# A change to a kernel

A Trainium2 kernel in raw Bass. Each change is traced through the code before it is run; then its result is given, and at the end why.

## The inputs

From the reference program:

~~~python
D_MODEL = 2048
BATCH = 1
SEQ = 256
DEPTH = 1
CTX_LEN = 256
GRID_W = 64
EPS = 1e-6
N_MOD = 6
CONV_DIM = 2048
CONV_WIDTH = 31
DN_HEADS = 16
DN_DK = 128
DN_DV = 128
DN_QK = DN_HEADS * DN_DK
DN_V = DN_HEADS * DN_DV
SHORT_CONV = 5
CHUNK = 64
PEER_HEADS = 8
PEER_KEYS = 128
PEER_EXPERTS = PEER_KEYS * PEER_KEYS
PEER_QDIM = 256
PEER_HALF = PEER_QDIM // 2
PEER_TOPK = 16
PEER_BLOCK = 128
COL_GLU = 2 * CONV_DIM
COL_QKV = 2 * DN_QK + DN_V
COL_Z = DN_V
COL_AB = 4 * DN_HEADS
COL_BR = 2 * D_MODEL
IN_COLS = COL_GLU + COL_QKV + COL_Z + COL_AB + COL_BR
BRANCH_WIDTH = 1024
N_BRANCH = 3
A_HEADS = 8
A_KEY = 128
A_VAL = BRANCH_WIDTH // A_HEADS
A_FDIM = A_HEADS * A_KEY
A_CHUNK = 64
B_HEADS = 8
B_HDIM = BRANCH_WIDTH // B_HEADS
B_CONV = 4
B_C = 8.0
C_HDIM = 64
C_HEADS = BRANCH_WIDTH // C_HDIM
C_GROUPS = 2
C_STATE = 128
C_CONV = 4
C_CHUNK = 128
C_CONV_DIM = BRANCH_WIDTH + 2 * C_GROUPS * C_STATE
IN_COLS_2 = sum(SPLITS)
_first_inputs = second_inputs
def setup_inputs(seed=0):
    out = dict(first_inputs(seed))
    for name, value in second_inputs(seed + 1).items():
        if name != "x":
            out[name + "_2"] = value
    return out
def setup_inputs(seed=0):
    import zlib
    import numpy as np
    out = dict(_drawn_inputs(seed))
    spreads = {}
    factors = {'conv_b': 3.73,
     'conv_ln_g': 2.973,
     'conv_ln_b': 5.666,
     'dn_norm_g': 3.004,
     'ssd_d_2': 28.961}
    for name, (base, spread) in spreads.items():
        noise = np.random.default_rng([zlib.crc32(name.encode()), seed]).standard_normal(out[name].shape)
        drawn = base * np.exp(spread * noise) if base else spread * noise
        out[name] = jnp.asarray(drawn.astype(out[name].dtype))
    for name, factor in factors.items():
        out[name] = (out[name] * factor).astype(out[name].dtype)
    return out
~~~

## The kernel

This version passes the check below. Parts that the changes do not touch are left out, as marked.

~~~python
import concourse.bass as bass
from concourse import mybir
from contextlib import ExitStack
P = 128
D = 2048
KT = D // P
L = 256
EPS = 1e-6
SLOTS = 4
HEADS = 16
SHORT = 5
WIDTH = 31
# ... lines 13 to 31 left out
def flat(ap):
    return ap.rearrange("p s c -> p (s c)")
class Core:
# ... lines 35 to 37 left out
        sem = lambda name: ctx.enter_context(nc.semaphore(name))
        at = -(-nc.sbuf_base // 32) * 32
# ... lines 40 to 47 left out
        self.mod_x, self.mod_c = sb("mod_x", [P, 96]), sb("mod_c", [P, 32])
        self.gain1, self.gain2 = sb("gain1", [P, 32]), sb("gain2", [P, 16])
        self.eps, self.neg_a = sb("eps", [P, 2]), sb("neg_a", [P, 1])
        self.gst = sb("gst", [P, 4, 2])[:]
        self.norm_cols = sb("norm_cols", [P, 48])
        self.ps = [ctx.enter_context(nc.psum_tensor(f"bank{b}", [P, 512], F32)) for b in range(8)]
# ... lines 54 to 59 left out
        self.tile_done, self.tile_out = sem("tile_done"), sem("tile_out")
        self.tokens_in, self.taps_in, self.eps_set = sem("tokens_in"), sem("taps_in"), sem("eps_set")
        self.raw_loaded = [sem(f"weights_in_raw{r}") for r in range(2)]
        self.hi_done, self.lo_done, self.half_done = sem("weights_hi"), sem("weights_lo"), sem("half_multiplied")
# ... lines 64 to 73 left out
    def sem(self, stage, name):
        if stage not in self.stage_sems:
            taken = self.stage_sems[stage] = []
            def finish():
                self.nc.clear_and_free_semaphores(taken)
                self.nc.all_engine_barrier()
            stage.callback(finish)
        self.stage_sems[stage].append(self.nc.alloc_semaphore(name))
        return self.stage_sems[stage][-1]
    def t(self, slot, n):
        return self.arena[:, slot:slot + n, :]
    def r(self, slot, n):
        return self.rounded[slot // 4][:, slot % 4:slot % 4 + n, :]
# ... lines 87 to 156 left out
        def evacuate(eng):
            with eng.Fori(0, groups) as g:
                for r in range(SLOTS):
                    eng.wait_ge(k.tile_done, g * SLOTS + (s0 + r + 1))
                    evac(eng, g * SLOTS + r, k.ps[r][:, 0:n]).then_inc(k.tile_out, 1)
# ... lines 162 to 230 left out
        sem = k.raw_loaded[r] if following is None else k.slot_loaded[r]
# ... lines 232 to 297 left out
def first_stage(k, w, following, side_sync):
# ... lines 299 to 305 left out
    RING = 6
# ... lines 307 to 309 left out
    piece = lambda n: flat(k.t(96 + 8 * (n % RING), 8))
# ... lines 311 to 316 left out
    both = k.silu_c[:].rearrange("p (b t) -> p t b", b=2)
# ... lines 318 to 320 left out
    with ExitStack() as stage:
        sem = lambda n: k.sem(stage, f"first_{n}")
# ... lines 323 to 326 left out
        squared, added, summed, root, inverse, normed = (sem(n) for n in (
# ... lines 328 to 411 left out
        def _(act):
# ... lines 413 to 421 left out
            def context(t):
                act.activation(tile(48, t), tokens(t)[:, L:2 * L], ACT.Identity, bias=k.mod_c[:, t:t + 1],
                               scale=k.gain1[:, KT + t:KT + t + 1]).then_inc(c_done, 1)
            def evacuate(j):
                act.wait_ge(k.half_done, 2 * (s + j + 1))
                act.wait_ge(c_done, j // 2 + 1)
                act.activation(tile(GATE, j), k.ps[j % 4][:, 0:L], ACT.Sigmoid).then_inc(k.tile_out, 1)
# ... lines 429 to 446 left out
            for t in range(KT):
                act.wait_ge(normed, t + 1)
                act.activation(k.r(HI + t, 1)[:, 0, :], tokens(t)[:, 0:L], ACT.Identity, bias=k.mod_x[:, t:t + 1],
                               scale=k.gain1[:, t:t + 1]).then_inc(h_high, 1)
# ... lines 451 to 534 left out
def grid_conv_side(k):
# ... lines 536 to 539 left out
    piece = lambda p: flat(k.t(160 + 8 * (p % 2), 8))
    sums = [flat(k.t(176 + 2 * a, 2)) for a in range(2)]
# ... lines 542 to 608 left out
        at = COL_AT["b_mod"][0] + 32
# ... lines 610 to 621 left out
def channel_norm(k, name, tile, tiles, per_sum, n, scale, bias, tmp0, before=None, after=None, beside=None):
    nc = k.nc
    tmp = lambda r: k.t(tmp0 + 2 * r, 2).rearrange("p s c -> p (s c)")[:, 0:n]
    sums = 4 // per_sum
    bank = (lambda r: k.ps[r]) if per_sum == 1 else (lambda r: k.ps[0])
    nafter = 2 if after is not None else 1
    with ExitStack() as stage:
        sem = lambda s: k.sem(stage, f"{name}_{s}")
        activated, squared, summed, root, inverse, scaled = (sem(s) for s in (
# ... lines 631 to 661 left out
        def _(act):
            with act.Fori(0, tiles // 4) as g:
# ... lines 664 to 666 left out
                for r in range(sums):
                    act.wait_ge(summed, g * sums + (r + 1))
                    act.activation(tmp(r), bank(r * per_sum)[:, 0:n], ACT.Sqrt, bias=bias,
                                   scale=scale).then_inc(root, 1)
# ... lines 671 to 699 left out
def query_stage(k, w, hi, lo, w_next):
# ... lines 701 to 708 left out
    with ExitStack() as stage:
        sem = lambda n: k.sem(stage, f"query_{n}")
        summed, meaned, centred, squared, added, step, silued = (sem(n) for n in (
# ... lines 712 to 752 left out
            def evacuate(j):
                act.wait_ge(k.half_done, 2 * (s + j + 1))
                act.copy(k.t(160 + j, 1)[:, 0, :], k.ps[j % 4][:, 0:L]).then_inc(k.tile_out, 1)
# ... lines 756 to 803 left out
def conv_stage(k, w, following3, scratch):
# ... lines 805 to 820 left out
    with ExitStack() as stage:
        sem = lambda n: k.sem(stage, f"conv_{n}")
# ... lines 823 to 826 left out
        sq_done, summed, pick_set, split_high, split_low = (sem(n) for n in (
            "squared", "summed", "pick_set", "split_high", "split_low"))
        root, inverse, norm_out = ([sem(f"{n}_{m}") for m in ("keys", "queries")] for n in ("root", "inverse", "norm_out"))
# ... lines 830 to 902 left out
        def _(pe):
            def sums(first, last):
                for n in range(first, last):
                    if n == 0:
                        pe.wait_ge(pick_set, 2)
                    pe.wait_ge(sq_done, n + 1)
                    h, out = (n, k.ps[7][0:HEADS, :]) if n < HEADS else (n - HEADS, k.ps[4][0:HEADS, 0:L])
                    pe.matmul(out, one_row(h), flat(square(n)), start=(h == 0), stop=(h == HEADS - 1)).then_inc(summed, 1)
# ... lines 911 to 957 left out
        def _(act):
            def evacuate(j):
                act.wait_ge(tile_ready, j + 1)
                act.copy(k.t(64 + j, 1)[:, 0, :], k.ps[j % 4][:, 0:L]).then_inc(tile_kept, 1)
# ... lines 962 to 976 left out
            for t in range(KT):
                act.wait_ge(ln_scaled, t + 1)
                act.activation(x(t), x(t), ACT.Silu, bias=k.col("ln_b")[:, t:t + 1],
                               scale=k.col("ln_g")[:, t:t + 1]).then_inc(ln_done, 1)
# ... lines 981 to 1119 left out
        at = slice(32 * b, 32 * b + 32)
# ... lines 1121 to 1135 left out
def delta_prepare(k, w, hi, lo, slot_of, following3, scratch):
# ... lines 1137 to 1162 left out
    with ExitStack() as stage:
        sem = lambda n: k.sem(stage, f"prep_{n}")
# ... lines 1165 to 1262 left out
        def _(act):
# ... lines 1264 to 1268 left out
            def evacuate(j):
                act.wait_ge(k.half_done, 2 * (s + j + 1))
                if j == 0:
                    act.wait_ge(k.spilled, 80)
                if j == 24:
                    act.wait_ge(k.last_spilled, 16)
                if j == 32:
                    for b in range(2):
                        act.wait_ge(m_out[b], 16 * HEADS // 2)
                        act.wait_ge(aq_out[b], 16 * HEADS // 2)
                act.activation(k.t(slot_of(j), 1)[:, 0, :], k.ps[j % 4][:, 0:L],
                               ACT.Sigmoid if j >= 32 else ACT.Copy).then_inc(k.tile_out, 1)
            def gates(q):
                act.wait_ge(k.tile_out, e0 + 4 * q + 4)
# ... lines 1283 to 1295 left out
            def differences(h, d):
# ... lines 1297 to 1299 left out
                for c in range(CHUNKS):
                    ins = act.activation(e[h % 2][:, d, c, :], grow[h % 2][:, d, c, :], ACT.Relu,
                                         bias=percol(k.gsum, h, c, d), scale=-1.0)
                if d == 1:
                    ins.then_inc(relu_done, 1)
            def decays(h, d):
                act.wait_ge(relu_done, h + 1)
                for c in range(CHUNKS):
                    ins = act.activation(e[h % 2][:, d, c, :], e[h % 2][:, d, c, :], ACT.Exp,
                                         bias=lnbeta(h, c, d), scale=-1.0)
# ... lines 1310 to 1362 left out
        def _(dve):
            def low(j, q):
                dve.wait_ge(k.hi_done, 2 * (s + j) + q + 1)
                dve.tensor_tensor(k.staged(1, q), k.raw(j % 2)[:, q * 1024:(q + 1) * 1024], k.staged(0, q),
                                  ALU.subtract).then_inc(k.lo_done, 1)
            def differences(h):
# ... lines 1369 to 1371 left out
                for d in range(2):
                    ins = dve.tensor_tensor(e[h % 2][:, d], gsum4[:, :, d, h:h + 1].broadcast_to([P, CHUNKS, P]),
                                            grow[h % 2][:, d], ALU.subtract)
                ins.then_inc(diff_done, 1)
            def matrices(h):
# ... lines 1377 to 1380 left out
                kk = k.ps[4 + h % 2][:].unsqueeze(1).broadcast_to([P, 2, 512])
                dve.scalar_tensor_tensor(out=wide(m_[h % 2]), in0=kk, scalar=-1.0, in1=wide(e[h % 2]), op0=ALU.mult,
                                         op1=ALU.mult).then_inc(n_done, 1)
            def attention(h):
                dve.wait_ge(eg_done, h + 1)
                q = query(h).rearrange("p c t -> p (c t)").unsqueeze(1).broadcast_to([P, 2, L])
                qk = k.ps[6 + h % 2][:, 0:L].unsqueeze(1).broadcast_to([P, 2, L])
# ... lines 1388 to 1395 left out
            def substitute():
                for n in range(4):
                    v = blk[n % 2].rearrange("p (i j) -> p i j", j=32)
                    dve.wait_ge(zeroed, n + 1)
                    for i in range(30):
# ... lines 1401 to 1406 left out
                        dve.tensor_tensor(p, v[:, r, t:t + 1].broadcast_to([P, nr, ncol]),
                                          v[:, t:t + 1, c].broadcast_to([P, nr, ncol]), ALU.mult).then_inc(sub_step, 1)
# ... lines 1409 to 1445 left out
def delta_scan(k, y_slot, gate_slot, z_slot, hi_slot, lo_slot, scratch):
    nc = k.nc
    four = lambda ap: ap.rearrange("p (c t) -> p c t", t=P)
    both = lambda ap: ap.rearrange("p (d c t) -> p d c t", d=2, t=P)
    flat4 = lambda ap: ap.rearrange("p c t -> p (c t)")
    at = lambda slot, n: flat(k.t(slot, n))
# ... lines 1452 to 1456 left out
    USES = 10
# ... lines 1458 to 1467 left out
    bank = lambda b: four(k.ps[b][:])
    S, O = (0, 1), (2, 3)
    o = lambda h: k.t(lo_slot + h, 1)[:, 0, :]
    square, root = k.t(194, 1)[:, 0, :], k.t(195, 1)[:, 0, :]
    W0, W1, X5, T0, T1, Y5, Z5, X6, N, Z6 = range(10)
    sums = lambda h: k.ps[4 + (USES * (h + 1) + (N if h + 1 < HEADS else W0)) % 4][:, 0:L]
# ... lines 1474 to 1479 left out
    col = lambda ap, h, d: ap.rearrange("p (c d h) -> p c d h", c=CHUNKS, d=2)[:, :, d, h:h + 1].broadcast_to([P, CHUNKS, P])
# ... lines 1481 to 1483 left out
    with ExitStack() as stage:
        sem = lambda n: k.sem(stage, f"dn_{n}")
# ... lines 1486 to 1490 left out
        tr_ready, ksc_done, kneg_done, vtok_done, w_ready, o_ready, o_kept, gated = (sem(n) for n in (
            "turned", "k_scaled", "k_negated", "v_kept", "w_ready", "o_ready", "o_kept", "gated"))
        squared, summed, rooted, inverted, o_gated, normed, o_high, o_low = (sem(n) for n in (
# ... lines 1494 to 1568 left out
        def _(pe):
# ... lines 1570 to 1676 left out
            def norm_sums(h):
                pe.wait_ge(squared, h + 1)
# ... lines 1679 to 1682 left out
                pe.matmul(sums(h), k.ones[:], square, start=True, stop=True).then_inc(summed, 1)
# ... lines 1684 to 1716 left out
        def _(act):
            def vnew(h, s):
                for d in range(2):
                    act.wait_ge(new_ready[d], 4 * h + s + 1)
                    act.copy(vn[d], bank(S[d])[:, 1, :]).then_inc(vn_done[d], 1)
            def values(n):
# ... lines 1723 to 1726 left out
                act.copy(vtok[n % 2], ahead(n, T1)).then_inc(vtok_done, 1)
            def x5_out(n):
# ... lines 1729 to 1731 left out
                act.copy(x5, ahead(n, X5)).then_inc(x5_kept, 1)
            def x6_out(n):
# ... lines 1734 to 1736 left out
                act.copy(x6, ahead(n, X6)).then_inc(x6_kept, 1)
            def z5_out(n):
# ... lines 1739 to 1743 left out
                for b in (0, 2):
                    act.copy(invt[n % 2][quarter(b), 0, :, quarter(b + 1)], z[quarter(b), :, quarter(b + 1)])
                act.copy(r6[quarter(2), :, quarter(3)], z[quarter(2), :, quarter(3)]).then_inc(z5_kept[0], 1)
            def z6_out(n):
                act.wait_ge(z6_ready, n + 1)
                act.copy(invt[n % 2][LOW, 0, :, HIGH], ahead(n, Z6)[LOW, :, HIGH]).then_inc(z6_kept[0], 1)
            def squares(h):
                act.wait_ge(o_kept, 2 * (h + 1))
                if h > 0:
                    act.wait_ge(summed, h)
                act.activation(square, o(h), ACT.Square).then_inc(squared, 1)
            def roots(h):
                act.wait_ge(summed, h + 1)
                if h > 0:
                    act.wait_ge(normed, h)
                act.activation(root, sums(h), ACT.Sqrt, bias=k.eps[:, 0:1], scale=1.0 / P).then_inc(rooted, 1)
            def high(h):
                act.wait_ge(normed, h + 1)
                act.activation(k.r(hi_slot + h, 1)[:, 0, :], o(h), ACT.Copy).then_inc(o_high, 1)
# ... lines 1763 to 1793 left out
        def _(dve):
            def scaled(n, dst, table, done):
# ... lines 1796 to 1843 left out
            def inverse(h):
                dve.wait_ge(rooted, h + 1)
                dve.reciprocal(root, root).then_inc(inverted, 1)
            def gate(h):
                dve.wait_ge(squared, h + 1)
                dve.scalar_tensor_tensor(out=o(h), in0=o(h), scalar=k.col("dn_g"), in1=k.t(z_slot + h, 1)[:, 0, :],
                                         op0=ALU.mult, op1=ALU.mult).then_inc(o_gated, 1)
            def normalize(h):
                dve.wait_ge(inverted, h + 1)
                dve.wait_ge(o_gated, h + 1)
                dve.tensor_tensor(o(h), o(h), root, ALU.mult).then_inc(normed, 1)
            def low(h):
                dve.wait_ge(o_high, h + 1)
                dve.tensor_tensor(k.r(lo_slot + h, 1)[:, 0, :], o(h), k.r(hi_slot + h, 1)[:, 0, :],
                                  ALU.subtract).then_inc(o_low, 1)
# ... lines 1859 to 1863 left out
            scaled(0, kneg, k.negegc, kneg_done)
            scaled(0, ksc[0], k.kdec, ksc_done)
            for h in range(HEADS):
# ... lines 1867 to 1873 left out
                if n < HEADS:
                    scaled(n, ksc[n % 2], k.kdec, ksc_done)
                new_state(h, 1)
                if n < HEADS:
                    y5_out(n)
                    scaled(n, kneg, k.negegc, kneg_done)
# ... lines 1880 to 1888 left out
                if 1 <= h < 5:
                    q = h - 1
                    if q == 0:
                        dve.wait_ge(y_in, 16)
                    dve.tensor_tensor(k.t(y_slot + 4 * q, 4), k.t(y_slot + 4 * q, 4), k.t(gate_slot + 4 * q, 4),
                                      ALU.mult).then_inc(gated, 1)
            normalize(HEADS - 2)
            gate(HEADS - 1)
            low(HEADS - 2)
            inverse(HEADS - 1)
            normalize(HEADS - 1)
            low(HEADS - 1)
def elementwise(k, name, ops):
    with ExitStack() as stage:
        finished = k.sem(stage, f"{name}_finished")
        block = stage.enter_context(k.nc.Block())
        @block.vector
        def _(dve):
            for op in ops:
                op(dve).then_inc(finished, 1)
def output_stage(k, weights, o_hi, o_lo, br_slot, y_slot, x_slot, following3, x_saved):
    nc = k.nc
    s, e0 = k.raws, k.evacs
    tiles = 48
    halves = 2 * tiles
    w = lambda j: weights[j // 16][j % 16]
# ... lines 1915 to 1925 stand in the diff
            sp.dma_start(k.t(x_slot, 16), k.i["x"]).then_inc(x_in, 16)
            for j in range(2, tiles):
                sp.wait_ge(k.lo_done, 2 * (s + j - 2) + 2)
                sp.dma_start(k.raw(j % 2), w(j)).then_inc(k.raw_loaded[j % 2], 16)
                if j in (36, 38, 40, 42):
                    c = (j - 36) * 2
                    sp.wait_ge(x_done, KT)
                    sp.dma_start(x_saved[:, c:c + 4], k.t(X1 + c, 4)).then_inc(k.saved, 16)
                if j == 43:
                    sp.wait_ge(k.half_done, 2 * (s + 32))
                    sp.dma_start(flat(k.t(KEYS, 8)), k.i["peer_keys"]).then_inc(k.keys_in, 16)
                    sp.dma_start(k.iota, k.i["cst"][:, 256 + 16 * P:256 + 17 * P]).then_inc(k.keys_in, 16)
            load_next(k, sp, None, following3, s + tiles)
            sp.wait_ge(k.saved, 64)
        @block.tensor
        def _(pe):
            def sums(m):
                pe.wait_ge(squared, m + 1)
                for tt in range(2):
                    mm = pe.matmul(k.ps[4 + tt][:, 0:1], tile(SQ, m % 4)[:, tt * P:(tt + 1) * P], k.ones[:, 0:1],
                                   start=(m == 0), stop=(m == KT - 1))
                mm.then_inc(summed, 1)
            def spread_row():
                pe.wait_ge(inverted, 1)
                for tt in range(2):
                    mm = pe.matmul(k.ps[6][:, tt * P:(tt + 1) * P], inverse[:, tt:tt + 1].broadcast_to([P, P]), k.ident[:],
                                   start=True, stop=True)
# ... lines 1953 to 1982 stand in the diff
                if q == 0:
                    act.wait_ge(k.raw_loaded[j % 2], 16 * ((s + j) // 2) + 16)
                act.wait_ge(k.half_done, 2 * (s + j) + q - 1)
                act.activation(k.staged(0, q), k.raw(j % 2)[:, q * 1024:(q + 1) * 1024], ACT.Copy).then_inc(k.hi_done, 1)
            def merged_high(m):
                act.wait_ge(merged, m + 1)
                act.activation(k.r(M_HI + m, 1), k.t(M_LO + m, 1), ACT.Copy).then_inc(m_high, 1)
            def square(m):
                act.wait_ge(x_done, m + 1)
# ... lines 1992 to 2023 stand in the diff
            def low(j, q):
                dve.wait_ge(k.hi_done, 2 * (s + j) + q + 1)
                dve.tensor_tensor(k.staged(1, q), k.raw(j % 2)[:, q * 1024:(q + 1) * 1024], k.staged(0, q),
                                  ALU.subtract).then_inc(k.lo_done, 1)
            def merge(m):
                dve.wait_ge(k.half_done, 2 * (s + m + 1))
                dve.tensor_tensor(tile(br_slot, m), k.ps[m % 4][:, 0:L], tile(br_slot, m), ALU.mult).then_inc(k.tile_out, 1)
                dve.wait_ge(k.tile_out, e0 + m + 1)
                dve.tensor_tensor(tile(br_slot, m), tile(br_slot, m), tile(y_slot, m), ALU.add).then_inc(merged, 1)
            def merged_low(m):
                dve.wait_ge(m_high, m + 1)
                dve.tensor_tensor(k.r(M_LO + m, 1), k.t(M_LO + m, 1), k.r(M_HI + m, 1), ALU.subtract).then_inc(m_low, 1)
            def residual(m):
                if m == 0:
                    dve.wait_ge(x_in, 16)
                dve.wait_ge(k.half_done, 2 * (s + 16 + m + 1))
# ... lines 2040 to 2065 stand in the diff
TOPK = 16
def expert_input(k, u, hi, lo, q_slot, key_slot, score_slot, w_slot, acts_dram, v):
    nc = k.nc
    s, e0 = k.raws, k.evacs
    tiles = u.shape[0]
    UNITS = 2 * PEER_HEADS
    CHOOSE, TURN, PLACE = 56, 4, 64
    LAST = CHOOSE + TURN + PLACE
    row = lambda slot: k.t(slot, 1)[:, 0, :]
    keys = flat(k.t(key_slot, 8)).rearrange("p (f h n) -> p f h n", f=2, h=PEER_HEADS)
    scores = flat(k.t(score_slot, 16))
    i1, i2, wrow = row(197), row(198), row(199)
    i1t, i2t, wt = row(192), row(193), row(194)
    hot1, hot2 = (row(196 + m).rearrange("p (t n) -> p t n", n=P) for m in range(2))
    weights = k.t(w_slot, P)
    spare = w_slot + 32
    early, late = (lambda r: row(spare + r % 2)), (lambda r: row(198 + r % 2))
    work = [(193, 194, 196), (spare + 2, spare + 3, spare + 4)]
    with ExitStack() as stage:
        sem = lambda n: k.sem(stage, f"peer_{n}")
        scored, copied, step, tail, exp_done, turned, columns, hots, placed, hots_read, kept = (sem(n) for n in (
            "scored", "scores_copied", "select_step", "softmax_step", "softmax_exp", "turned", "columns", "one_hots",
            "weights_placed", "one_hots_read", "weights_kept"))
        block = stage.enter_context(nc.Block())
        @block.sync
        def _(sp):
# ... lines 2092 to 2095 left out
            def spill(t0, g, r, buffer):
                sp.wait_ge(k.tile_out, g * SLOTS + (e0 + t0 + r + 1))
# ... lines 2098 to 2115 left out
            for r in range(SLOTS):
                sp.wait_ge(k.act_out[r % 2], 32)
                sp.dma_start(row(192 + r), acts_dram[r]).then_inc(k.act_in[r], 16)
# ... lines 2119 to 2124 left out
        def _(pe):
# ... lines 2126 to 2137 left out
            def half(t0, g, r, q, first):
                if q == 0 and not first:
                    pe.wait_ge(k.tile_out, g * SLOTS + (e0 + t0 + r - 3))
# ... lines 2141 to 2148 left out
                mm.then_inc(k.half_done, 1)
# ... lines 2150 to 2188 left out
        def _(act):
            def high(t0, g, r, q):
                if q == 0:
                    act.wait_ge(k.raw_loaded[r % 2], g * 32 + (16 * ((s + t0 + r) // 2) + 16))
                act.wait_ge(k.half_done, g * (2 * SLOTS) + (2 * (s + t0 + r) + q - 1))
                act.activation(k.staged(0, q), k.raw(r % 2)[:, q * 1024:(q + 1) * 1024], ACT.Copy).then_inc(k.hi_done, 1)
            def evacuate(t0, g, r, buffer, first=False):
                act.wait_ge(k.half_done, g * (2 * SLOTS) + 2 * (s + t0 + r + 1))
                if not first:
                    act.wait_ge(k.act_out[r % 2], g * 32 + 16 * ((t0 + r) // 2))
                act.activation(buffer(r), k.ps[r % 4][:, 0:L], ACT.Gelu_apprx_tanh).then_inc(k.tile_out, 1)
            def scores_kept(first):
                for b in range(first, first + 4):
                    act.wait_ge(scored, b + 1)
                    act.copy(scores[:, b * 512:(b + 1) * 512], k.ps[4 + b % 4][:]).then_inc(copied, 1)
            def keep(g, r):
                act.wait_ge(hots_read, g * (2 * SLOTS) + (2 * r + 2))
                at = bass.ds(g * SLOTS * 4 + 4 * r, 4)
                act.copy(weights[:, :, at].rearrange("p n t -> p t n"),
# ... lines 2208 to 2235 left out
            for r in range(SLOTS):
# ... lines 2237 to 2239 left out
                if r == 0:
                    act.wait_ge(tail, 1)
                    act.activation(wrow, row(194), ACT.Exp).then_inc(exp_done, 1)
            for m, dst in enumerate((i1t, i2t, wt)):
                act.wait_ge(turned, m + 1)
                act.copy(dst, k.ps[4 + m][:, 0:L]).then_inc(columns, 1)
# ... lines 2246 to 2256 left out
        def _(dve):
            def low(t0, g, r, q):
                dve.wait_ge(k.hi_done, g * (2 * SLOTS) + (2 * (s + t0 + r) + q + 1))
                dve.tensor_tensor(k.staged(1, q), k.raw(r % 2)[:, q * 1024:(q + 1) * 1024], k.staged(0, q),
                                  ALU.subtract).then_inc(k.lo_done, 1)
            count = [0]
            def choose(n):
                cand, eq, small = (row(slot) for slot in work[n % 2])
# ... lines 2265 to 2300 left out
                yield after(dve.tensor_tensor(cand.rearrange("p (a b) -> p a b", b=TOPK),
                                              value[:, 0, :].unsqueeze(2).broadcast_to([P, TOPK, TOPK]),
                                              value[:, 1, :].unsqueeze(1).broadcast_to([P, TOPK, TOPK]), ALU.add), .43)
# ... lines 2304 to 2310 left out
                for f, dst in enumerate((i1, i2)):
                    ready()
                    yield after(dve.tensor_tensor(eq3, partf[:, f, :].unsqueeze(2).broadcast_to([P, TOPK, TOPK]),
                                                  k.iota[:, 0:TOPK].unsqueeze(1).broadcast_to([P, TOPK, TOPK]),
                                                  ALU.is_equal), .43)
                    ready()
                    yield after(dve.tensor_tensor(eq3, eq3, indexf[:, f, :].unsqueeze(1).broadcast_to([P, TOPK, TOPK]),
# ... lines 2318 to 2341 left out
            e3 = row(194).rearrange("p (u j) -> p u j", j=TOPK)
            total = row(196)[:, 208:224]
            low(CHOOSE, 0, 0, 0)
            dve.wait_ge(step, count[0])
            dve.tensor_tensor(e3, w3, w3[:, :, 0:1].broadcast_to([P, 16, TOPK]), ALU.subtract).then_inc(tail, 1)
# ... lines 2347 to 2353 left out
            dve.tensor_tensor(w3, w3, total.unsqueeze(2).broadcast_to([P, 16, TOPK]), ALU.mult).then_inc(tail, 1)
# ... lines 2355 to 2358 left out
            def one_hots(g, r, q, first):
# ... lines 2360 to 2365 left out
                dve.tensor_tensor(hot2, k.iota.unsqueeze(1).broadcast_to([P, 2, P]),
                                  i2t[:, at].unsqueeze(2).broadcast_to([P, 2, P]), ALU.is_equal).then_inc(hots, 1)
# ... lines 2368 to 2380 left out
def expert_output(k, v, act_slot, acts_dram, x_slot, gate, x_saved, following3, sum_slot, scaled_slot):
# ... lines 2382 to 2388 left out
    with ExitStack() as stage:
        added, weighted, a_high, a_low, x_in, kept, kept2, turned = (k.sem(stage, f"expert_{n}") for n in (
            "added", "acts_weighted", "acts_high", "acts_low", "x_in", "tokens0_kept", "tokens1_kept", "turned"))
        ytok = lambda tt: flat(k.t(act_slot + 8 * tt, 8))
        cols_set, squared, square_read, scaled_done = (k.sem(stage, f"expert_{n}") for n in (
            "norm_cols", "squared", "square_read", "scaled"))
        both, ones_gains = k.norm_cols[:, 0:16], k.norm_cols[:, 16:48].rearrange("p (m c) -> p m c", c=2)
        total = lambda m: k.t(sum_slot + m, 1)[:, 0, :]
        scaled = lambda m: k.t(scaled_slot + m, 1)[:, 0, :]
# ... lines 2398 to 2400 left out
        def _(pool):
# ... lines 2402 to 2405 left out
            for m in range(KT):
                pool.wait_ge(added, m + 1)
                pool.tensor_tensor(scaled(m), total(m), both[:, m:m + 1].broadcast_to([P, L]), ALU.mult).then_inc(scaled_done, 1)
        @block.sync
        def _(sp):
# ... lines 2411 to 2423 left out
            sp.dma_start(k.t(x_slot, KT), x_saved).then_inc(x_in, 16)
# ... lines 2425 to 2434 left out
        def _(pe):
            def group(g, first, last):
                for r in range(SLOTS):
                    pe.wait_ge(a_low, g * SLOTS + (r + 1))
                    for q in range(2):
# ... lines 2440 to 2448 left out
                        mm.then_inc(k.half_done, 1)
            def sums(m):
                if m == 0:
                    pe.wait_ge(kept2, 4)
                    pe.wait_ge(cols_set, 3)
                pe.wait_ge(squared, m + 1)
                for tt in range(2):
                    mm = pe.matmul(k.ps[6 + tt][:, 0:2], square(m)[:, tt * P:(tt + 1) * P], ones_gains[:, m, :],
                                   start=(m == 0), stop=(m == KT - 1))
                mm.then_inc(square_read, 1)
# ... lines 2459 to 2462 left out
            for m in range(KT):
# ... lines 2464 to 2470 left out
                if m >= 4:
                    sums(m - 4)
            for m in range(KT - 4, KT):
                sums(m)
        @block.scalar
        def _(act):
            def group(g, first):
                for r in range(SLOTS):
                    if not (first and r < 2):
                        act.wait_ge(k.half_done, g * (2 * SLOTS) + (2 * (s + r) - 2))
                    act.wait_ge(weighted, g * SLOTS + (r + 1))
                    act.activation(part(0, r), acts(r), ACT.Copy).then_inc(a_high, 1)
# ... lines 2483 to 2487 left out
            act.wait_ge(k.half_done, 2 * (s + tiles))
            for b in range(4):
                act.copy(ytok(0)[:, 512 * b:512 * b + 512], k.ps[b][:]).then_inc(kept, 1)
            for m in range(KT):
# ... lines 2492 to 2494 left out
                act.activation(square(m), total(m), ACT.Square).then_inc(squared, 1)
        @block.vector
        def _(dve):
# ... lines 2498 to 2501 left out
            def group(g, last, first=False):
                for r in range(SLOTS):
# ... lines 2504 to 2506 left out
                    dve.tensor_tensor(part(1, r), acts(r), part(0, r), ALU.subtract).then_inc(a_low, 1)
# ... lines 2508 to 2516 left out
            dve.wait_ge(k.half_done, 2 * (s + tiles))
            for b in range(4):
                dve.tensor_copy(ytok(1)[:, 512 * b:512 * b + 512], k.ps[4 + b][:]).then_inc(kept2, 1)
            dve.wait_ge(x_in, 16)
# ... lines 2521 to 2532 left out
def dt_product(k, h_slot):
    H = 16
    with ExitStack() as stage:
# ... lines 2536 to 2549 left out
        def _(act):
            act.wait_ge(dt_ready, 1)
            act.copy(k.dt_raw[0:H, :], k.ps[0][0:H, 0:L]).then_inc(kept, 1)
F_AT, BX_AT, Q_AT, I_AT, XBC_AT, ZA_AT, BZ_AT, CZ_AT = 64, 72, 80, 88, 96, 108, 116, 124
# ... lines 2554 to 2557 left out
def mixers(k, w, hi, lo, following3, sum_slot, hi_slot, lo_slot, x_saved):
# ... lines 2559 to 2565 left out
    fs, t1s, keys, sums = F_AT, 148, 132, 140
# ... lines 2567 to 2576 left out
    level_mask = lambda l: (k.ident if l < 0 else masks[:, l, :]).unsqueeze(1).broadcast_to([P, 4, P])
# ... lines 2578 to 2604 left out
    with ExitStack() as stage:
        sem = lambda n: k.sem(stage, f"mix_{n}")
# ... lines 2607 to 2610 left out
        rgw_in, lam_a, lam_v, rg_conv, gated, sig, rg_a, rg_x, rg_r, rg_th, rg_root, rg_u, rg_h, rg_out = (sem(n) for n in (
            "rg_weights_in", "lam_act", "lam_dve", "rg_conv", "rg_gates_ready", "rg_sigmoids", "rg_act", "rg_x", "rg_r",
            "rg_th", "rg_root", "rg_u", "rg_h", "rg_out"))
        masks_in, turned, vtok_done, diff_done, e_done, qk_done, scored, masked, summed, off_ready, off_done, o_ready, o_done = (
            sem(n) for n in ("masks_in", "turned", "vtok_done", "diff_done", "e_done", "qk_done", "scored", "masked",
                             "summed", "off_ready", "off_done", "o_ready", "o_done"))
        z_silu, x_silu, ssd_conv, xs_turned, xdt_done, cb_ready, cb_done, row_ready, row_diff, row_exp, lm_done, y_ready, y_done = (
            sem(n) for n in ("z_silu", "x_silu", "ssd_conv", "xs_turned", "xdt_done", "cb_ready", "cb_done", "row_ready",
# ... lines 2619 to 2623 left out
        n_act, n_dve, row_set, scaled, h_high, h_low, wdt_in, wdt_high, wdt_low, dt_ready, final_done, x_out = (sem(n) for n in (
# ... lines 2625 to 2627 left out
        def have(eng, j):
            eng.wait_ge(k.tile_out, e0 + j + 1)
# ... lines 2630 to 2649 left out
        def _(pool):
            pool.memset(one, 1.0).then_inc(ones_set, 1)
            for i in range(28):
                pool.wait_ge(masked, 4 + i + 1)
                if i >= 4:
                    pool.wait_ge(summed, i - 3)
                pool.tensor_tensor(diag[:, i % 4, :], diag[:, i % 4, :], tmp[i % 2], ALU.add).then_inc(summed, 1)
        @block.tensor
        def _(pe):
# ... lines 2659 to 2670 left out
            def rg_gates(p):
# ... lines 2672 to 2682 left out
                mm.then_inc(gated, 1)
# ... lines 2684 to 2777 left out
            def spread(dst, src):
# ... lines 2779 to 2846 left out
        def _(act):
# ... lines 2848 to 2852 left out
            def evacuate(j):
                act.wait_ge(k.half_done, 2 * (s + j + 1))
                if j == 16:
                    act.wait_ge(x_out, 16)
                func = ACT.Sigmoid if j >= BEFORE_GATES + PLAIN_GATES else ACT.Copy
                act.activation(place(j), k.ps[j % 4][:, 0:L], func).then_inc(k.tile_out, 1)
# ... lines 2859 to 2885 left out
            def sigmoids(p, b):
# ... lines 2887 to 2890 left out
                for m, (dst, bias) in enumerate(((rs, "ba"), (igs, "bx"))):
                    act.activation(tile(dst, h), k.ps[4 + 2 * (p % 2) + b][:, m * L:(m + 1) * L], ACT.Sigmoid,
                                   bias=k.col(bias)[:, h:h + 1]).then_inc(sig, 1)
# ... lines 2894 to 3311 left out
def branch_outputs(k, w, x_slot, x_saved, gain, out):
# ... lines 3313 to 3321 left out
    with ExitStack() as stage:
        sem = lambda n: k.sem(stage, f"final_{n}")
        x_in, gated, added, squared, prescaled, summed, root, inverted, row_ready, scaled, stored = (sem(n) for n in (
# ... lines 3325 to 3339 left out
        def _(pe):
            def sums(m):
                pe.wait_ge(squared, m + 1)
                for tt in range(2):
                    mm = pe.matmul(k.ps[4 + tt][:, 0:1], tile(SQ, m % 4)[:, tt * P:(tt + 1) * P], k.ones[:, 0:1],
                                   start=(m == 0), stop=(m == KT - 1))
                mm.then_inc(summed, 1)
# ... lines 3347 to 3370 left out
        def _(act):
# ... lines 3372 to 3381 left out
            def prescale(m):
                act.wait_ge(squared, m + 1)
                act.activation(x(m), x(m), ACT.Identity, scale=gain[:, m:m + 1]).then_inc(prescaled, 1)
# ... lines 3385 to 3391 left out
            for tt in range(2):
                act.wait_ge(summed, KT)
                act.activation(inverse[:, tt:tt + 1], k.ps[4 + tt][:, 0:1], ACT.Sqrt, bias=k.eps[:, 0:1],
                               scale=1.0 / D).then_inc(root, 1)
# ... lines 3396 to 3398 left out
        def _(dve):
# ... lines 3400 to 3429 left out
            row = k.ps[6][:, 0:L].unsqueeze(1).broadcast_to([P, 4, L])
# ... lines 3431 to 3474 left out
def _weights(w, kt=KT):
# ... lines 3476 to 3558 left out
~~~

## The check

Each version is built for the chip and then run in the instruction-level simulator with its race detector on. The run must end, and the outputs must be finite and agree with the reference within bounds. A version can fail by a data race, a semaphore race, a deadlock, NaN or inf, wrong values, a read of memory that it has not written, or a refusal by the build. The simulator fills memory that was never written with NaN and refuses most reads of bytes that still belong to an earlier tile. The race detector takes semaphore waits and drains, with what follows from them, as order. Queue order serves between TensorE's matmuls and transposes, except in the row-tile case below; on another engine it does not order a compute instruction's write after an earlier compute instruction's read, whatever the distance. It also counts as data races, when nothing orders them, two engines on one PSUM bank and 32-partition quadrant, reads included; two matmuls from different row tiles of one tiling mode into one bank and quadrant; and two Pool instructions in which different Q7 cores both read or both write the same 16 partitions, the cores being counted from each operand's start partition. A wait on an engine's compute instruction covers its earlier compute instructions. Most reads of SBUF or PSUM bytes last written under another tensor's name are refused, padding included.

## Change 1, to the kernel above

~~~diff
--- before.py
+++ after.py
@@ -1915,11 +1915,21 @@
     tile = lambda slot, j: k.t(slot + j, 1)[:, 0, :]
     M_HI, M_LO, X1, T_HI, T_LO, SQ, Q, KEYS = 96, 64, 80, 32, 48, 112, 64, 104
     inverse = k.gst[:, 0, :]
+    WIDE = L + 2
+    UH_AT, UL_AT = (116, 120, 124, 128, 132, 136), (140, 144, 148, 152, 156, 176)
+    piece = lambda at, n: flat(k.r(at[n], 4))[:, 0:3 * WIDE].rearrange("p (k c) -> p k c", c=WIDE)
+    u_hi, u_lo = ((lambda m, at=at: piece(at, m // 3)[:, m % 3, :]) for at in (UH_AT, UL_AT))
+    shift_of = lambda n: k.mod_x[:, 48 + 3 * n:48 + min(KT, 3 * n + 3)].unsqueeze(2).broadcast_to([P, min(KT - 3 * n, 3), 2])
+    shift_at = lambda at, n: piece(at, n)[:, 0:min(KT - 3 * n, 3), L:WIDE]
+    row = tile(192, 0)
+    shifted = k.norm_cols[:, 0:KT]
     with ExitStack() as stage:
         sem = lambda n: k.sem(stage, f"outs_{n}")
-        x_in, gated, merged, m_high, m_low, x_done, squared, spread, summed, root, inverted, row_ready, scaled, t_high, t_low = (
-            sem(n) for n in ("x_in", "gated", "merged", "m_high", "m_low", "x_done", "squared", "prescaled", "summed", "root",
+        x_in, gated, merged, m_high, m_low, x_done, squared, summed, root, inverted, row_ready, scaled, t_high, t_low = (
+            sem(n) for n in ("x_in", "gated", "merged", "m_high", "m_low", "x_done", "squared", "summed", "root",
                              "inverted", "row_ready", "scaled", "t_high", "t_low"))
+        u_high, u_low, shift_high, shift_low, row_kept, q_scaled, shift_kept = (sem(n) for n in (
+            "u_high", "u_low", "shift_high", "shift_low", "row_kept", "q_scaled", "shift_kept"))
         block = stage.enter_context(nc.Block())
         @block.sync
         def _(sp):
@@ -1953,30 +1963,33 @@
                 mm.then_inc(row_ready, 1)
             for i in range(halves):
                 j, q = i // 2, i % 2
-                if i == 64:
-                    sums(14)
-                    sums(15)
-                    spread_row()
                 if q == 0 and j >= 4:
                     pe.wait_ge(k.tile_out, e0 + j - 3)
                 pe.wait_ge(k.lo_done, 2 * (s + j) + q + 1)
                 hi, lo = ((lambda kt: k.r(o_hi + kt, 1)[:, 0, :]), (lambda kt: k.r(o_lo + kt, 1)[:, 0, :])) if j < 16 else (
                     (lambda kt: k.r(M_HI + kt, 1)[:, 0, :]), (lambda kt: k.r(M_LO + kt, 1)[:, 0, :])) if j < 32 else (
-                    (lambda kt: k.r(T_HI + kt, 1)[:, 0, :]), (lambda kt: k.r(T_LO + kt, 1)[:, 0, :]))
-                out = k.ps[j % 4][:, 0:L]
+                    u_hi, u_lo)
+                out = k.ps[j % 4][:, 0:L if j < 32 else WIDE]
                 for m in range(8):
                     wh, wl = (k.staged(p, q)[:, m * P:(m + 1) * P] for p in range(2))
                     kt = 8 * q + m
                     if j == 16:
                         pe.wait_ge(m_low, kt + 1)
                     if j == 32:
-                        pe.wait_ge(t_low, kt + 1)
+                        if kt == 0:
+                            pe.wait_ge(shift_low, 6)
+                        pe.wait_ge(u_low, kt + 1)
                     pe.matmul(out, wh, hi(kt), start=(kt == 0), stop=False)
                     pe.matmul(out, wh, lo(kt), start=False, stop=False)
                     mm = pe.matmul(out, wl, hi(kt), start=False, stop=(kt == KT - 1))
                 mm.then_inc(k.half_done, 1)
                 if 37 <= i < 64 and i % 2:
                     sums((i - 37) // 2)
+                if i == 65:
+                    sums(14)
+                    sums(15)
+                if i == 67:
+                    spread_row()
         @block.scalar
         def _(act):
             def high(j, q):
@@ -1992,32 +2005,47 @@
                 if m >= 4:
                     act.wait_ge(summed, m - 3)
                 act.activation(tile(SQ, m % 4), tile(X1, m), ACT.Square).then_inc(squared, 1)
-            def prescale(m):
-                act.activation(tile(T_LO, m), tile(X1, m), ACT.Identity, scale=k.gain2[:, m:m + 1]).then_inc(spread, 1)
+            def rounded_high(m):
+                act.wait_ge(x_done, m + 1)
+                act.activation(u_hi(m)[:, 0:L], tile(X1, m), ACT.Identity, scale=k.gain2[:, m:m + 1]).then_inc(u_high, 1)
+            def token_high(m):
+                act.wait_ge(scaled, m + 1)
+                act.activation(k.r(T_HI + m, 1)[:, 0, :], tile(T_LO, m), ACT.Identity,
+                               bias=k.mod_x[:, 48 + m:49 + m]).then_inc(t_high, 1)
             def evacuate(m):
                 act.wait_ge(k.half_done, 2 * (s + 32 + m + 1))
-                act.activation(tile(Q, m), k.ps[m % 4][:, 0:L], ACT.Copy).then_inc(k.tile_out, 1)
+                act.activation(shifted[:, m:m + 1], k.ps[m % 4][:, L:L + 1], ACT.Copy).then_inc(shift_kept, 1)
+                act.wait_ge(shift_kept, m + 1)
+                act.wait_ge(q_scaled, m + 1)
+                act.activation(tile(Q, m), tile(Q, m), ACT.Identity, bias=shifted[:, m:m + 1]).then_inc(k.tile_out, 1)
             for i in range(halves):
                 high(i // 2, i % 2)
                 if i % 2 == 0 and 4 <= i < 36:
                     merged_high((i - 4) // 2)
+                if 24 <= i < 30:
+                    act.activation(shift_at(UH_AT, i - 24), shift_of(i - 24), ACT.Copy).then_inc(shift_high, 1)
                 if i % 2 == 0 and 36 <= i < 66:
                     square((i - 36) // 2)
-                if i % 2 and 37 <= i < 66:
-                    prescale((i - 37) // 2)
+                    rounded_high((i - 36) // 2)
                 if i == 65:
+                    rounded_high(15)
                     square(15)
+                if i == 67:
+                    act.wait_ge(summed, KT)
                     for tt in range(2):
-                        act.wait_ge(summed, KT)
                         act.activation(inverse[:, tt:tt + 1], k.ps[4 + tt][:, 0:1], ACT.Sqrt, bias=k.eps[:, 0:1],
                                        scale=1.0 / D).then_inc(root, 1)
-                    prescale(15)
-                    for m in range(KT):
-                        act.wait_ge(scaled, m // 4 + 1)
-                        act.activation(k.r(T_HI + m, 1)[:, 0, :], tile(T_LO, m), ACT.Identity,
-                                       bias=k.mod_x[:, 48 + m:49 + m]).then_inc(t_high, 1)
-                if i >= 67 and i % 2:
-                    evacuate((i - 67) // 2)
+                if i == 69:
+                    act.wait_ge(row_ready, 1)
+                    act.copy(row, k.ps[6][:, 0:L]).then_inc(row_kept, 1)
+                if i == 71:
+                    evacuate(0)
+                    evacuate(1)
+                if 71 <= i < 71 + KT:
+                    token_high(i - 71)
+                if i % 2 == 0 and 72 <= i < 95:
+                    evacuate((i - 68) // 2)
+            evacuate(14)
             evacuate(15)
         @block.vector
         def _(dve):
@@ -2040,26 +2068,54 @@
                 dve.scalar_tensor_tensor(out=tile(X1, m), in0=k.ps[m % 4][:, 0:L], scalar=k.mod_x[:, m + 32:m + 33],
                                          in1=tile(x_slot, m), op0=ALU.mult, op1=ALU.add).then_inc(x_done, 1)
                 dve.nop().then_inc(k.tile_out, 1)
+            def rounded_low(m):
+                dve.wait_ge(u_high, m + 1)
+                dve.scalar_tensor_tensor(out=u_lo(m)[:, 0:L], in0=tile(X1, m), scalar=k.gain2[:, m:m + 1],
+                                         in1=u_hi(m)[:, 0:L], op0=ALU.mult, op1=ALU.subtract).then_inc(u_low, 1)
+            def token(m):
+                dve.scalar_tensor_tensor(out=tile(T_LO, m), in0=tile(X1, m), scalar=k.gain2[:, m:m + 1], in1=row,
+                                         op0=ALU.mult, op1=ALU.mult).then_inc(scaled, 1)
+            def token_low(m):
+                dve.wait_ge(t_high, m + 1)
+                dve.scalar_tensor_tensor(out=k.r(T_LO + m, 1)[:, 0, :], in0=tile(T_LO, m), scalar=k.mod_x[:, 48 + m:49 + m],
+                                         in1=k.r(T_HI + m, 1)[:, 0, :], op0=ALU.add, op1=ALU.subtract).then_inc(t_low, 1)
+            def query_scaled(m):
+                dve.wait_ge(k.half_done, 2 * (s + 32 + m + 1))
+                dve.tensor_tensor(tile(Q, m), k.ps[m % 4][:, 0:L], row, ALU.mult).then_inc(q_scaled, 1)
             for i in range(halves):
+                if i == 65:
+                    residual(15)
                 low(i // 2, i % 2)
                 if i % 2 and 3 <= i < 35:
                     merge((i - 3) // 2)
                 if i % 2 == 0 and 4 <= i < 36:
                     merged_low((i - 4) // 2)
-                if i % 2 and 35 <= i < 67:
+                if 26 <= i < 32:
+                    dve.wait_ge(shift_high, i - 25)
+                    dve.tensor_tensor(shift_at(UL_AT, i - 26), shift_of(i - 26), shift_at(UH_AT, i - 26),
+                                      ALU.subtract).then_inc(shift_low, 1)
+                if i % 2 and 35 <= i < 65:
                     residual((i - 35) // 2)
+                if i % 2 and 37 <= i < 65:
+                    rounded_low((i - 37) // 2)
+                if i == 64:
+                    rounded_low(14)
                 if i == 65:
+                    rounded_low(15)
+                if i == 67:
                     dve.wait_ge(root, 2)
                     dve.reciprocal(inverse, inverse).then_inc(inverted, 1)
-                    dve.wait_ge(row_ready, 1)
-                    dve.wait_ge(spread, KT)
-                    row = k.ps[6][:, 0:L].unsqueeze(1).broadcast_to([P, 4, L])
-                    for c in range(4):
-                        dve.tensor_tensor(k.t(T_LO + 4 * c, 4), k.t(T_LO + 4 * c, 4), row, ALU.mult).then_inc(scaled, 1)
-                        for m in range(4 * c, 4 * c + 4):
-                            dve.wait_ge(t_high, m + 1)
-                            dve.scalar_tensor_tensor(out=k.r(T_LO + m, 1)[:, 0, :], in0=tile(T_LO, m), scalar=k.mod_x[:, 48 + m:49 + m],
-                                                     in1=k.r(T_HI + m, 1)[:, 0, :], op0=ALU.add, op1=ALU.subtract).then_inc(t_low, 1)
+                if i == 70:
+                    dve.wait_ge(row_kept, 1)
+                    query_scaled(0)
+                    query_scaled(1)
+                if i % 2 and 71 <= i < 96:
+                    query_scaled((i - 67) // 2)
+                if 70 <= i < 70 + KT:
+                    token(i - 70)
+                if 72 <= i < 72 + KT:
+                    token_low(i - 72)
+            query_scaled(15)
     k.raws += tiles
     k.evacs += tiles
 PEER_HEADS = 8
~~~

### Trace

1. The hunks in order.
 - Setup: adds `WIDE` = 258, six three-tile pieces each in `UH_AT` and `UL_AT`, `row` at slot 192 and `shifted` in `norm_cols[:, 0:16]`. `spread` goes and seven semaphores come.
 - PE: tiles 32 to 47 multiply `u_hi`/`u_lo` into 258 columns of `k.ps[j % 4]`. `sums(14)` and `sums(15)` move after i=65, `spread_row` after i=67.
 - ACT: `prescale` becomes `rounded_high`. `token_high` appears, the shift columns are written at i=24..29, and `row` is copied from bank 6 at i=69. `evacuate` now reads column L of the bank, then adds it to Q.
 - DVE: adds `rounded_low`, `token`, `token_low` and `query_scaled`, which reads columns 0:L of the same bank. `residual(15)` moves ahead of `low` at i=65.

2. Shapes and indices. Pieces hold 3*258 = 774 of the 1024 elements in four slots, and every start is a multiple of 4, so `k.r(at[n], 4)` stays within one `rounded` tensor. m=15 gives piece 5, index 0. `shift_of(5)` covers columns 63:64, shape [P,1,2], which matches `shift_at`. A 258-column fp32 output is 1032 bytes, inside one 2 KiB bank. Each operand is in SBUF or PSUM on an engine that may use it. No shape fails here.

3. Are the u tiles written before PE reads them? Columns 0:256 of `u_hi(m)` come from `rounded_high(m)`, and columns 256:258 from `shift_at` at i=24+n. The low halves come from `rounded_low` and from DVE at i=26+n. At j=32, PE waits `shift_low` 6, then `u_low` kt+1. `u_low` follows `u_high`, and `shift_low` follows `shift_high`, so both halves are covered. What else used slots 116 to 139, 140 to 159 and 176 to 179 at that time (`br_slot`, `y_slot`, `x_slot`) depends on call arguments that are left out, so nothing is claimed.

4. Can the start of the third group lock up? PE at i=65 needs `u_low` 16.
 - DVE at i=65 runs `residual(15)`, needing half_done 2(s+32), halves 0 to 63. Then `low(32,1)` needs ACT's `high`, which waits half_done 2s+64.
 - ACT at i=65 then runs `rounded_high(15)`, with `x_done` 16 met, and DVE runs `rounded_low(15)`.
 - `square(15)` waits `summed` 12, given by `sums(11)` after i=59.
 PE at i=65 proceeds, so there is no cycle.

5. Inverse and row. PE finishes `summed` 16 after i=65. ACT at i=67 needs halves up to 65, then takes roots. DVE at i=67 reciprocates and increments `inverted`. PE runs `spread_row` after i=67. ACT at i=69 needs halves up to 67, waits `row_ready`, and copies bank 6. DVE at i=70 waits `row_kept`. Every wait is fed by earlier work. Bank 6 now has one reader, ordered after its matmuls.

6. Slot release for banks 0 to 3. PE at j=36 (i=72) waits `tile_out` e0+33, which is `evacuate(0)` at ACT i=71, which needs `q_scaled` 1 from DVE i=70. In the middle, j=40 (i=80) waits for `evacuate(4)` at ACT i=76, which needs `query_scaled(4)` at DVE i=75. At the end, j=47 (i=94) waits for `evacuate(11)` at ACT i=90. The counts fit and the loop does not deadlock. Since `tile_out` comes after both `q_scaled` and `shift_kept`, PE's next write is ordered behind both readers.

7. Are the two readers ordered with each other? ACT:
 `act.wait_ge(k.half_done, 2 * (s + 32 + m + 1))`
 `act.activation(shifted[:, m:m + 1], k.ps[m % 4][:, L:L + 1], ...)`
 and only afterwards `act.wait_ge(q_scaled, m + 1)`. DVE:
 `dve.wait_ge(k.half_done, 2 * (s + 32 + m + 1))`
 `dve.tensor_tensor(tile(Q, m), k.ps[m % 4][:, 0:L], row, ALU.mult)`.
 Both read bank m % 4 on all 128 partitions. The PSUM page of the Trainium skill counts a ScalarE read against a VectorE read on one bank and quadrant as a collision, even at disjoint columns.

8. Might another wait order them? Take m=0. DVE issues `query_scaled(0)` at i=70 after `low(35,0)`. ACT's read is at i=71, after `high(35,1)`, which waits half_done 2s+70, halves 0 to 69. Half 69 needs `lo_done` of half 69, which DVE finishes before `low(35,0)`. So the newest DVE work covered is older than `query_scaled(0)`. In the other direction, DVE at i=70 has `row_kept` (ACT i=69) and `hi_done` for half 70 (ACT i=70), both before ACT's bank read. Nothing in DVE waits on `shift_kept`.

9. A middle trip, m=4: DVE `query_scaled(4)` at i=75 follows `low(37,1)`. ACT `evacuate(4)` at i=76 follows `high(38,0)`, which waits half_done 2s+75, halves to 74. Half 74 covers `low` of i=74 only, so DVE's i=75 read is uncovered. DVE at i=75 knows `hi_done` of half 75, which precedes ACT's read. The last, m=15: both run after the loops behind half_done alone, and both read bank 3. For these trips the pair has no order.

10. Remaining places. `token_low(m)` reads T_LO after `t_high`, which ACT raises after `scaled`, so the in-place write is ordered. `shifted` is written, then `shift_kept` is waited before its use as a bias. `tile(Q, m)` is read by ACT after `q_scaled`. Q overlays M_LO, whose last PE reads end with half 63, earlier than half 65.

11. Weighing: the deadlock and shape questions close on the printed lines. The ACT and DVE reads of one bank in `evacuate(m)` and `query_scaled(m)` are unordered on every schedule, since only a later wait joins them. m=0 or m=1 should be met first. The forecast is a data race report on PSUM banks 0 to 3; numeric errors would be secondary.

Verdict before the run: it fails with a data race (chance of passing: 4 in 100).

### Result

The version failed with a data race.

~~~text
PsumBankConflict: PSUM bank conflict (core 0): Activation READ(bank0) and the earlier DVE READ(bank0) both use PSUM bank 0, partitions 0-31, and nothing orders them: the earlier instruction is DVE instruction #2294 and engine Activation is only synchronized with DVE instructions through #2292.
Prior Instruction I-19192 : DVE TensorTensor wait:S[half_multiplied]>=258 out=[dt.float32@arena_set+16384:[[51200, 128], [1, 256]]] in=[dt.float32@bank0_set:[[512, 128], [1, 256]], dt.float32@arena_set+49152:[[51200, 128], [1, 256]]] op=AluOpType.mult  update:S[outs_q_scaled]++1
Current Instruction I-18684 : ACT Activation wait:S[half_multiplied]>=258 out=[dt.float32@norm_cols_set:[[48, 128], [1, 1]]] in=[dt.float32@bank0_set+256:[[512, 128], [1, 1]], 0, 1, 0] func=ActivationFunctionType.Copy  update:S[outs_shift_kept]++1
~~~

## Trying a fix

Step 7 found this fault. The DVE instruction #2294 is `query_scaled(0)`, and the Activation read is `evacuate(0)`; 258 is their shared `half_done` count, and #2292 falls short. The existing `q_scaled` wait must precede ACT's bank read, for every m; no new semaphore is needed.

~~~diff
--- before.py
+++ after.py
@@ -2015,7 +2015,7 @@
             def evacuate(m):
                 act.wait_ge(k.half_done, 2 * (s + 32 + m + 1))
+                act.wait_ge(q_scaled, m + 1)
                 act.activation(shifted[:, m:m + 1], k.ps[m % 4][:, L:L + 1], ACT.Copy).then_inc(shift_kept, 1)
                 act.wait_ge(shift_kept, m + 1)
-                act.wait_ge(q_scaled, m + 1)
                 act.activation(tile(Q, m), tile(Q, m), ACT.Identity, bias=shifted[:, m:m + 1]).then_inc(k.tile_out, 1)
             for i in range(halves):
~~~

ACT's read of column L now starts only after DVE's read of the same bank has completed, and `tile_out` still follows both before PE reuses the bank. No DVE or PE wait uses `shift_kept`, so moving the wait adds no cycle, and counts stay unchanged. The remaining risk is a fault hidden behind this one: the u slots may overlap left-out `br_slot`, `y_slot` or `x_slot` data, or later stages may misfit. That weighs little. Chance of passing: 89 in 100.

The patched version passed the check.

The simulator's pass confirms that the moved wait removes the race and adds no deadlock; the patched version was not run on a chip. The patch cures the fault and keeps the whole change. It gives up only the chance that ACT's column read runs before DVE's read. The try's "for every m" is too wide: for m=2 to 9 the wait inside `token_high(2m-3)` already ordered the pair.

## Why change 1 failed

Two engines on one PSUM bank and 32-partition quadrant need an order, reads included; the rule is the check's and the PSUM page's. Before the change only ACT read these banks in the third group, so no such pair existed. The page's measured collisions of ScalarE and VectorE reads on trn2 gave an error status and mostly wrong data, so overlapping reads would do harm on a chip.

The trace in hindsight. Steps 7 and 8 decided it, and the message bears both out for m=0. Step 9 is false for m=4: before `evacuate(4)` at i=76 ACT runs `token_high(5)`, whose wait for `scaled` 6 covers `token(5)`, which DVE runs at i=75 after `query_scaled(4)`, so that pair is ordered. The same holds for m=2 to 9, so step 11's "unordered on every schedule" is true only of m=0, 1 and 10 to 15.

The pass of the patched version closes, for the simulator, the slot overlays that step 3 left open because call arguments are not printed, and bears out the deadlock findings of steps 4 to 6. Step 11 expected m=0 or m=1 to be met first, and it was m=0.

To carry over. When a change gives a second engine an access, reads included, to a PSUM bank and 32-partition quadrant, check that a wait standing before one of the two accesses orders them, even at disjoint columns; a wait placed after the access orders only what follows.
